# A change to a kernel

A Trainium2 kernel in raw Bass. Each change is traced through the code before it is run; then its result is given, and at the end why.

## The inputs

From the reference program:

~~~python
D_MODEL = 1024
BATCH = 1
SEQ = 1024
DEPTH = 2
DEC_BATCH = 8
DEC_SEQ = 1
PAST_LEN = 4096
PAGE_SIZE = 128
N_A_LAYERS = DEPTH // 2
N_B_LAYERS = DEPTH - N_A_LAYERS
HG_HEAD_K = 128
HG_HEADS = D_MODEL // HG_HEAD_K
HG_HEAD_V = D_MODEL // HG_HEADS
HG_KEY_DIM = HG_HEADS * HG_HEAD_K
HG_VAL_DIM = HG_HEADS * HG_HEAD_V
HG_CHUNK = 64
ATT_HEAD_DIM = 64
ATT_Q_HEADS = D_MODEL // ATT_HEAD_DIM
ATT_KV_HEADS = max(1, ATT_Q_HEADS // 8)
ATT_GROUP = ATT_Q_HEADS // ATT_KV_HEADS
ATT_Q_DIM = ATT_Q_HEADS * ATT_HEAD_DIM
WINDOW = 128
ATT_BLOCK = WINDOW
ROPE_THETA = 500000.0
ROT_DIM = ATT_HEAD_DIM // 4
NORM_EPS = 1e-6
MASK_VALUE = -1e30
kernel_name = 'yoco_hgrn2_swa_sink_decode_step'
F32 = jnp.float32
_drawn_inputs = setup_inputs
def setup_inputs(seed: int = 0) -> dict:
    key = jax.random.key(seed)
    ks = jax.random.split(key, 20)
    D = D_MODEL
    w_rows = min(WINDOW, PAST_LEN)
    a_in = 2 * HG_KEY_DIM + 2 * HG_VAL_DIM
    b_in = 2 * ATT_Q_DIM
    kv_out = 2 * ATT_KV_HEADS * ATT_HEAD_DIM
    nrm = jax.random.normal
    return {
        'x_prompt': nrm(ks[0], (BATCH, SEQ, D), F32),
        'x_sample': nrm(ks[1], (DEC_BATCH, DEC_SEQ, D), F32),
        'state_hgrn': 0.5 * nrm(ks[2], (N_A_LAYERS, DEC_BATCH, HG_HEADS, HG_HEAD_K, HG_HEAD_V), F32),
        'cache_k_win': nrm(ks[3], (DEC_BATCH, w_rows, ATT_KV_HEADS, ATT_HEAD_DIM), F32),
        'cache_v_win': nrm(ks[4], (DEC_BATCH, w_rows, ATT_KV_HEADS, ATT_HEAD_DIM), F32),
        'a_norm': 1.0 + 0.05 * nrm(ks[5], (N_A_LAYERS, D), F32),
        'a_w_in': nrm(ks[6], (N_A_LAYERS, D, a_in), F32) * D ** -0.5,
        'a_lb_logits': nrm(ks[7], (N_A_LAYERS, HG_KEY_DIM), F32),
        'a_gnorm': 1.0 + 0.05 * nrm(ks[8], (N_A_LAYERS, HG_HEAD_V), F32),
        'a_w_out': nrm(ks[9], (N_A_LAYERS, HG_VAL_DIM, D), F32) * HG_VAL_DIM ** -0.5,
        'kv_norm': 1.0 + 0.05 * nrm(ks[10], (D,), F32),
        'w_kv': nrm(ks[11], (D, kv_out), F32) * D ** -0.5,
        'b_norm': 1.0 + 0.05 * nrm(ks[12], (N_B_LAYERS, D), F32),
        'b_w_in': nrm(ks[13], (N_B_LAYERS, D, b_in), F32) * D ** -0.5,
        'b_sinks': nrm(ks[14], (N_B_LAYERS, ATT_Q_HEADS), F32),
        'b_w_out': nrm(ks[15], (N_B_LAYERS, ATT_Q_DIM, D), F32) * ATT_Q_DIM ** -0.5,
        'final_norm': 1.0 + 0.05 * nrm(ks[16], (D,), F32),
    }
def setup_inputs(seed=0):
    import zlib
    import numpy as np
    out = dict(_drawn_inputs(seed))
    spreads = {}
    factors = {'b_norm': 8.0, 'b_sinks': 8.0}
    for name, (base, spread) in spreads.items():
        noise = np.random.default_rng([zlib.crc32(name.encode()), seed]).standard_normal(out[name].shape)
        drawn = base * np.exp(spread * noise) if base else spread * noise
        out[name] = __import__('jax').numpy.asarray(drawn.astype(out[name].dtype))
    for name, factor in factors.items():
        out[name] = (out[name] * factor).astype(out[name].dtype)
    return out
~~~

## The kernel

This version passes the check below. Parts that the changes do not touch are left out, as marked.

~~~python
from contextlib import ExitStack
import concourse.bass as bass
from concourse import mybir
D = 1024
P = 128
KT = D // P
SEQ, DEC = 1024, 8
T = SEQ + DEC
NU = 3
TU = T // NU
TQ = T // 4
HEADS = 8
NC = SEQ // P
# ... lines 14 to 27 left out
NBLK = N_B3 + KT
HK = KT // 2
NQ = 4 * NC
# ... lines 31 to 36 stand in the diff
    if 0 <= tail < HEADS:
        slots[0] += [("O0", tail, "act"), ("O1", tail, "act"), ("OS", tail, "act")]
    if 0 <= rec < HEADS:
        slots[0] += [(f"D{i}", rec, "dve") for i in range(NC // 2)]
# ... lines 41 to 51 left out
GROUPS = [g for it in range(HEADS + 2) for g in turn_groups(it)]
# ... lines 53 to 60 left out
NBANK_R = 5
def unit_bank(u):
    if u < 2 * NU:
        return u
    if u // NU == N_KV + 1:
        return (4, 5, 0)[u % NU]
    return u % (2 if NU * N_B2 <= u < NU * (N_BO + KT) else 3)
# ... lines 68 to 84 left out
def build(nc, ctx, ins, outs):
# ... lines 86 to 88 left out
    x_d, w_d, gain_d, lbl_d, st_d, lmask_d, imask_d, ident_d, cs_d, amask_d, smask_d, sink_d, sinks_d, kc_d, vc_d, xt_d, xs_d = ins
# ... lines 90 to 110 left out
    WR = sb("WR", [P, 3, KT, P], fp32)
    WH, WL = sb("WH", [P, 3, KT, P], fp32r), sb("WL", [P, 3, KT, P], fp32r)
    RB = sb("RB", [P, T], fp32)
    ones = sb("ones", [P, P], fp32)
    ident = sb("ident", [P, P], fp32)
    gain = sb("gain", [P, 5, KT], fp32)
    eps = sb("eps", [P, 1], fp32)
# ... lines 118 to 120 left out
    RAWF, RAWQ, RAWV = (sb(n, [P, T], fp32, ra) for n in ("RAWF", "RAWQ", "RAWV"))
# ... lines 122 to 137 left out
    lmask = sb("lmask", [P, NL, P // 2], u8, ra)
    imask = sb("imask", [P, P], u8, ra)
    lbw = sb("lbw", [P, 4, HEADS], fp32, ra)
# ... lines 141 to 147 stand in the diff
    SG = (VD, VK)
    RESO = (sb("RESO0", [P, T], fp32, r1), sb("RESO1", [P, T], fp32, r3))
    SQ1 = sb("SQ1", [P, T], fp32, r2)
# ... lines 151 to 187 left out
    SQ = sb("SQ", [P, 2, TU], fp32, re_)
    SQA = sb("SQA", [P, T], fp32, re_)
    G = [ctx.enter_context(nc.psum_tensor(f"G{i}", [P, 512], fp32)) for i in range(3)]
    R = [ctx.enter_context(nc.psum_tensor(f"R{i}", [P, 512], fp32)) for i in range(NBANK_R)]
    U = [*G, *R[2:5]]
    RP = (R[3], R[4], R[0])
    def sem(name):
        return ctx.enter_context(nc.semaphore(name))
    const_in = sem("const_in")
    masks_in = sem("masks_in")
    lbl_exp = sem("lbl_exp")
# ... lines 199 to 204 stand in the diff
    rstd_done = sem("rstd_done")
    spread = sem("spread")
    rb_done = sem("rb_done")
    raw_in0 = sem("raw_in0")
    raw_in1 = sem("raw_in1")
    raw_in2 = sem("raw_in2")
    gained = sem("gained")
    hi_done = sem("hi_done")
    lo_pool = sem("lo_pool")
    lo_dve = sem("lo_dve")
    unit_done = sem("unit_done")
    unit_read = sem("unit_read")
# ... lines 217 to 244 left out
    setup_dve = sem("setup_dve")
# ... lines 246 to 252 left out
    res_in1 = sem("res_in1")
    h1_out0 = sem("h1_out0")
# ... lines 255 to 262 stand in the diff
    k_out = sem("k_out")
    kb_done = sem("kb_done")
# ... lines 265 to 305 left out
    gated = sem("gated")
    raw_half = [sem(f"raw_half{i}") for i in range(6)]
# ... lines 308 to 315 stand in the diff
    slice_hi = sem("slice_hi")
    slice_lo = sem("slice_lo")
# ... lines 318 to 325 left out
    raw_in = (raw_in0, raw_in1, raw_in2)
# ... lines 327 to 330 left out
    def seg(i):
        return slice(i * TU, (i + 1) * TU)
# ... lines 333 to 343 left out
    def lo_value(n):
        return (lo_pool, n + 1) if n < N_KV else (lo_dve, n - N_KV + 1)
# ... lines 346 to 364 left out
    def res_tile(u):
        return RES[u % 6 // 3][:, seg(u % 3)]
# ... lines 367 to 375 left out
    def _(sp):
        def load_weights(n):
            if n >= 3:
                sp.wait_ge(*lo_value(n - 3))
            sp.dma_start(WR[:, n % 3], w_d[n]).then_inc(raw_in[n % 3], 16)
        def load_half(h):
# ... lines 382 to 400 stand in the diff
                sp.wait_ge(group_done, group_value(r - 1, "OS"))
            sp.dma_start(SS[:], st_d[r]).then_inc(ss_in, 16)
# ... lines 403 to 408 left out
        load_weights(3)
        load_weights(4)
        def sample_values(r):
            sp.wait_ge(unit_read, 9 * r + 9)
            sp.dma_start(vs_d[r], RAWV[:, SEQ:T]).then_inc(vs_out, 16)
# ... lines 414 to 436 left out
        for it in range(HEADS + 1):
# ... lines 438 to 463 left out
        def first_residual(m):
            if m >= 2:
                sp.wait_ge(unit_read, NU * (N_AO + m - 2) + 3)
# ... lines 467 to 475 left out
        for m in range(KT):
            load_weights(N_AO + 3 + m)
            sp.wait_ge(unit_read, NU * (N_AO + m) + 3)
# ... lines 479 to 493 left out
        def store_gate(g):
            j, i = divmod(g, NU)
            sp.wait_ge(gate_silu, g + 1)
            sp.dma_start(sg_d[:, j, seg(i)], EV2[:, seg(i)]).then_inc(sg_out[i], 16)
# ... lines 498 to 512 left out
        def second_residual(u):
# ... lines 514 to 518 left out
            if u >= 6:
                sp.wait_ge(unit_read, out_unit(0, 0, 0) + u - 5)
            sp.dma_start(res_tile(u), h1_d[:, m, seg(i)]).then_inc(seg_res[u % 6], 16)
        def store_output(i, m):
            sp.wait_ge(y_done, KT * i + m + 1)
            sp.dma_start(y_d[:, m, seg(i)], H1[:, m, seg(i)]).then_inc(y_out, 16)
# ... lines 525 to 556 left out
    def _(pool):
# ... lines 558 to 562 left out
        def rest_part(n):
            pool.wait_ge(hi_done, n + 1)
            nc.gpsimd.tensor_tensor(WL[:, n % 3], WR[:, n % 3], WH[:, n % 3].bitcast(fp32), ALU.subtract
                                    ).then_inc(lo_pool, 1)
        def prepare(n):
            if n < N_KV:
                rest_part(n)
            elif n < N_BO:
                gain_weights(n, GAIN_KV if n < N_B1 else GAIN_B)
        def products(r):
# ... lines 573 to 576 left out
            for l in range(NL):
# ... lines 578 to 581 left out
                nc.gpsimd.tensor_tensor(dst, decay(l, 0), decay(l, 1), ALU.mult).then_inc(fp_step, 1)
            nc.gpsimd.tensor_copy(DECC[:, r % 2, NC:], FG[:, SEQ:T]).then_inc(fp_done, 1)
        def update_k(r, l):
# ... lines 585 to 591 left out
            nc.gpsimd.tensor_tensor(low, low, decay(l, 1).unsqueeze(2).broadcast_to([P, SEQ // (2 * h), h]), ALU.mult
                                    ).then_inc(upd_k, 1)
        def decode_parts(r):
            pool.wait_ge(ss_in, 16 * (r + 1))
# ... lines 596 to 608 stand in the diff
                if slot == 0:
                    products(r)
                if slot < NL:
# ... lines 612 to 614 left out
        for n in range(N_G + 5, N_AO + 2):
            prepare(n)
# ... lines 617 to 624 left out
        def gate_product(g):
            i = g % NU
            pool.wait_ge(gate_sig, g + 1)
            nc.gpsimd.tensor_tensor(EV2[:, seg(i)], EV2[:, seg(i)], EV[:, seg(i)], ALU.mult).then_inc(gate_silu, 1)
        def normalise(q):
# ... lines 630 to 632 left out
            nc.gpsimd.tensor_tensor(sp_, sp_, small[:, q % 2, 4, :].unsqueeze(2).broadcast_to(
                [P, 4, keys.stop - keys.start]), ALU.mult).then_inc(p_done, 1)
# ... lines 635 to 661 left out
        for i in range(NU):
            for m in range(KT if i < NU - 1 else KT - 1):
                u = KT * i + m
                pool.wait_ge(sq2_done, u + 1)
                if m == 0:
                    ins = nc.gpsimd.tensor_copy(SQA[:, seg(i)], SQ[:, u % 2])
                else:
                    pool.wait_ge(sq2_added, u)
                    ins = nc.gpsimd.tensor_tensor(SQA[:, seg(i)], SQA[:, seg(i)], SQ[:, u % 2], ALU.add)
                ins.then_inc(sq2_added, 1)
        pool.wait_ge(rb2_done, NU + 1)
        for m in range(6, KT):
            pool.wait_ge(y_gain, m - 5)
# ... lines 675 to 680 stand in the diff
            link[0] += 1
            ins.then_inc(act_link, 1)
            act.wait_ge(act_link, link[0])
        def prepare(n):
            if n >= NBLK:
                return
            if N_KV <= n < N_BO:
                act.wait_ge(gained, n - N_KV + 1)
            else:
                act.wait_ge(raw_in[n % 3], 16 * (n // 3 + 1))
            if n >= 3:
                act.wait_ge(unit_done, NU * n - 6)
            nc.scalar.activation(WH[:, n % 3], WR[:, n % 3], ACT.Copy).then_inc(hi_done, 1)
        def prepare_half(h):
            act.wait_ge(raw_half[h % 6], 16 * (h // 6 + 1))
            if h < 6:
                act.wait_ge(unit_done, NU * (N_B2 + 3 + h // 2))
            elif h < KT:
# ... lines 699 to 701 left out
            else:
                act.wait_ge(unit_done, out_unit(0, 2, h - KT) + 1)
            nc.scalar.activation(half_tile(WH, WXH, h), raw_tile(h), ACT.Copy).then_inc(hi_done, 1)
        def gates(h):
            act.wait_ge(unit_read, 9 * h + 3)
# ... lines 707 to 709 left out
                act.wait_ge(upd_k, NL * (h - 1) + 1)
                act.wait_ge(fp_done, h)
# ... lines 712 to 718 stand in the diff
            chained(nc.scalar.activation(K[h % 2][:], RAWF[:], ACT.Sigmoid, scale=-1.0))
            nc.scalar.activation(K[h % 2][:], K[h % 2][:], ACT.Copy, scale=lb2[:, h, 1:2]).then_inc(k_done, 1)
        def query_gate(h):
            act.wait_ge(unit_read, 9 * h + 6)
# ... lines 723 to 728 left out
            nc.scalar.activation(QDEC[:, h % 2], RAWQ[:, SEQ:T], ACT.Sigmoid)
            nc.scalar.activation(QM[:, :, 0:32], RAWQ[:, 0:SEQ].rearrange("p (c w) -> p c w", w=32), ACT.Sigmoid
# ... lines 731 to 737 left out
        def copy_head(p):
            for name, cols in (("O0", half(0)), ("O1", half(1))):
                act.wait_ge(group_done, group_value(p, name))
                nc.scalar.activation(A[:, p, cols], bank(p, name)[:], ACT.Copy).then_inc(read_act, 1)
# ... lines 742 to 744 left out
            nc.scalar.activation(OSR[:], bank(p, "OS")[:, 0:2 * P], ACT.Copy).then_inc(read_act, 1)
# ... lines 746 to 753 left out
        def norm_head(m):
# ... lines 755 to 757 left out
            nc.scalar.activation(RNQ[:], bank(m, "N")[:, 0:TQ], ACT.Ln, scale=1.0 / P, bias=eps[:]).then_inc(read_act, 1)
            act.wait_ge(read_act, READ_COUNT["N", m])
            nc.scalar.activation(RNQ[:], RNQ[:], ACT.Exp, scale=-0.5).then_inc(rn_done, 1)
        def gate_sigmoid(m):
            act.wait_ge(unit_read, GATE_UNITS * 3 + NU * m + 3)
            if m < 2:
                act.wait_ge(ss_done, HEADS)
# ... lines 765 to 790 stand in the diff
        act.wait_ge(spread, 3)
        nc.scalar.activation(RB[:, SEQ:T], R[0][:, 0:DEC], ACT.Copy).then_inc(rb_done, 1)
        nc.scalar.preload_act_table_set("sigmoid_and_others")
        for it in range(HEADS + 1):
            p, r = it - 2, it - 1
            for slot in range(9):
                if slot % 3 == 0 and (it or slot):
                    prepare(3 * it + slot // 3 + 2)
# ... lines 799 to 819 left out
        def cut_output(k):
            act.wait_ge(g_done, k + 1)
            nc.scalar.activation(GR[:, GAT[k], :], A[:, k, :], ACT.Copy).then_inc(cut_hi, 1)
# ... lines 823 to 834 left out
        prepare(N_AO)
# ... lines 836 to 838 left out
        prepare(N_AO + 1)
# ... lines 840 to 843 left out
        def square(m, n, base, sq):
            act.wait_ge(unit_read, NU * n + 3)
            if m:
# ... lines 847 to 857 stand in the diff
            act.wait_ge(unit_read, NU * (N_AO + m) + 3)
            nc.scalar.activation(XL[:, m, :], H1[:, m, :], ACT.Copy).then_inc(cut_hi, 1)
            square(m, N_AO + m, 0, SQ1)
        prepare(N_KV + 2)
        rms(1)
        prepare(N_KV + 3)
        act.wait_ge(k_rot, 1)
        nc.scalar.activation(KNEG[:], KE[:, 0:SEQ], ACT.Copy, scale=-1.0).then_inc(kb_done, 1)
        for i in range(2):
            act.wait_ge(v_turned, i + 1)
            nc.scalar.activation(VP[:, 4 * i:4 * i + 4], R[3 + i][:].rearrange("p (c w) -> p c w", c=4), ACT.Copy
                                 ).then_inc(vp_done, 1)
        def gate_softplus(n, i):
            g = gate_unit(n, i)
            act.wait_ge(unit_read, NU * n + i + 1)
# ... lines 873 to 876 left out
            nc.scalar.activation(EV2[:, seg(i)], EV2[:, seg(i)], ACT.Ln, bias=1.0).then_inc(gate_soft, 1)
        def gate_exponential(g):
            act.wait_ge(gate_log, g + 1)
            nc.scalar.activation(EV2[:, seg(g % NU)], EV2[:, seg(g % NU)], ACT.Exp).then_inc(gate_sig, 1)
# ... lines 881 to 886 left out
        for j in range(HP):
            for i in range(NU):
                if i == 1:
                    prepare(N_BQ + j + 2)
                act.wait_ge(unit_done, NU * (N_BQ + j) + i + 1)
                if j:
                    act.wait_ge(q_shuffled, j)
                nc.scalar.activation(KE[:, seg(i)], G[i][:, 0:TU], ACT.Copy).then_inc(q_raw, 1)
        def exponentials(q):
# ... lines 896 to 898 left out
            for i in range(4):
                nc.scalar.activation(SP_[q % 2][:, i, keys], SP_[q % 2][:, i, keys], ACT.Exp, bias=sm[:, 0, i:i + 1],
                                     scale=-1.0, accum_out=sm[:, 2, i:i + 1])
            act.wait_ge(m_ready, q + 1)
            nc.scalar.activation(sm[:, 3, :], sm[:, 1, :], ACT.Exp).then_inc(p_exp, 1)
        def copy_early(q):
# ... lines 905 to 908 left out
            nc.scalar.activation(PT[:, 0, keys], R[2][:, keys], ACT.Copy).then_inc(pt_early, 1)
        def cut_slice(q):
            act.wait_ge(gated, q + 1)
            act.wait_ge(unit_done, NU * N_BO)
            nc.scalar.activation(pair(XL, q), pair(A, q), ACT.Copy).then_inc(slice_hi, 1)
        for s in range(-3, NQ + 1):
# ... lines 915 to 928 left out
            if 15 <= s < 18:
                i = s - 15
                act.wait_ge(unit_done, NU * (N_BO - 1) + i + 1)
                act.wait_ge(gated, (11, 14, 16)[i])
                act.wait_ge(d_gated, 1)
                nc.scalar.activation(XL[:, 0:HK, seg(i)], A[:, 0:HK, seg(i)], ACT.Copy).then_inc(tile_hi, 1)
            if s == 22:
                act.wait_ge(d_gated, 2)
                nc.scalar.activation(XL[:, HK:HP, SEQ:T], A[:, HK:HP, SEQ:T], ACT.Copy).then_inc(dec_hi, 1)
# ... lines 938 to 944 left out
                exponentials(s + 2)
        for h in range(KT, 2 * KT):
# ... lines 947 to 955 stand in the diff
                act.wait_ge(rb2_done, NU)
                nc.scalar.activation(RB[:, seg(i)], RB[:, seg(i)], ACT.Exp, scale=-0.5).then_inc(rb2_done, 1)
        for i in range(NU):
            for m in range(KT):
                u = KT * i + m
                act.wait_ge(unit_read, out_unit(1, i, m) + 1)
                if u >= 2:
                    act.wait_ge(sq2_added, u - 1)
                nc.scalar.activation(SQ[:, u % 2], H1[:, m, seg(i)], ACT.Square).then_inc(sq2_done, 1)
                if i == 2 and m >= 6:
                    act.wait_ge(sq2_done, u + 1)
                    nc.scalar.activation(H1[:, m, seg(i)], H1[:, m, seg(i)], ACT.Copy, scale=gain[:, GAIN_F, m:m + 1]
# ... lines 968 to 971 left out
        for m in range(6, KT):
            act.wait_ge(y_pool, m - 5)
            act.dma_start(y_d[:, m, seg(2)], H1[:, m, seg(2)]).then_inc(y_out, 16)
    @block.vector
    def _(dve):
        def rest_part(n):
            dve.wait_ge(hi_done, n + 1)
            nc.vector.tensor_tensor(WL[:, n % 3], WR[:, n % 3], WH[:, n % 3].bitcast(fp32), ALU.subtract
                                    ).then_inc(lo_dve, 1)
        def prepare_half(h):
            dve.wait_ge(hi_done, N_BO + h + 1)
            nc.vector.tensor_tensor(half_tile(WL, WXL, h), raw_tile(h), half_tile(WH, WXH, h).bitcast(fp32), ALU.subtract
                                    ).then_inc(lo_dve, 1)
        def evacuate(u, i, dst):
            dve.wait_ge(unit_done, u + 1)
            nc.vector.tensor_tensor(dst[:, seg(i)], U[unit_bank(u)][:, 0:TU], RB[:, seg(i)], ALU.mult).then_inc(unit_read, 1)
# ... lines 988 to 992 left out
        def merge_diagonal(r, i):
            b = bank(r, f"D{i}")[:, 0:2 * 192].rearrange("p (c v w) -> p c v w", c=2, v=4)
            at = AT[:, 2 * i:2 * i + 2].rearrange("p c (v w) -> p c v w", v=4)
            dve.wait_ge(group_done, group_value(r, f"D{i}"))
            if READ_COUNT[f"D{i}", r] > 2:
                dve.wait_ge(read_dve, READ_COUNT[f"D{i}", r] - 2)
            nc.vector.copy_predicated(at, imask[:].rearrange("p (v w) -> p v w", v=4).unsqueeze(1).broadcast_to([P, 2, 4, 32]),
                                      b[:, :, :, 0:32]).then_inc(read_dve, 1)
            dve.wait_ge(read_dve, READ_COUNT[f"D{i}", r] - 1)
# ... lines 1002 to 1027 left out
        def first_query(r):
            dve.wait_ge(f_done, r + 1)
            dve.wait_ge(q_done, r + 1)
            if r:
                dve.wait_ge(group_done, group_value(r - 1, "O1"))
            odd = QM[:, :, 32:48]
            gates = FG[:, 0:SEQ].rearrange("p (c n two) -> p c n two", n=16, two=2)
            nc.vector.tensor_tensor(odd, QM[:, :, 1:32:2], gates[:, :, :, 1], ALU.mult).then_inc(q1_done, 1)
            qu = QU[:].rearrange("p (c n two) -> p c n two", n=16, two=2)
            nc.vector.tensor_tensor(qu[:, :, :, 0], QM[:, :, 0:32:2], gates[:, :, :, 0], ALU.mult)
            dve.wait_ge(q1_done, r + 1)
            nc.vector.tensor_tensor(qu[:, :, :, 1], odd, gates[:, :, :, 0], ALU.mult).then_inc(upd_q, 1)
# ... lines 1040 to 1048 left out
        def apply_query_gate(h):
            dve.wait_ge(q_sig, h + 1)
            dve.wait_ge(unit_read, 9 * h + 6)
# ... lines 1052 to 1054 left out
            nc.vector.tensor_tensor(QM[:, :, 0:32], QM[:, :, 0:32], RAWQ[:, 0:SEQ].rearrange("p (c w) -> p c w", w=32),
                                    ALU.mult).then_inc(q_done, 1)
        def decode_state(r):
            for i in range(2):
                dve.wait_ge(vd_in, 16 * (r + 1))
                dve.wait_ge(k_done, r + 1)
                nc.vector.tensor_tensor(VK[:, half(i)].rearrange("p (e b) -> p e b", b=DEC),
                                        VD[:, half(i)].rearrange("p (e b) -> p e b", b=DEC),
                                        K[r % 2][:, SEQ:T].unsqueeze(1).broadcast_to([P, 64, DEC]),
                                        ALU.mult).then_inc(ss_prod, 1)
# ... lines 1065 to 1069 left out
        def chunk_states(r):
# ... lines 1071 to 1073 left out
            for c in range(NC):
# ... lines 1075 to 1079 left out
                else:
                    dve.wait_ge(st_step, NC * r + c)
                    ins = nc.vector.scalar_tensor_tensor(ST[:, c, :], ST[:, c - 1, :], DECC[:, r % 2, c:c + 1], ps,
                                                         ALU.mult, ALU.add)
                ins.then_inc(st_step, 1)
        def apply_norm(m):
            dve.wait_ge(rn_in, 16 * (m + 1))
            nc.vector.scalar_tensor_tensor(A[:, m, :], A[:, m, :], gain[:, GAIN_O, m:m + 1], RN[:], ALU.mult, ALU.mult
                                           ).then_inc(norm_done, 1)
        def apply_gate(m):
            dve.wait_ge(g_sig, m + 1)
            nc.vector.tensor_tensor(SG[m % 2][:], SG[m % 2][:], GT[m][:], ALU.mult).then_inc(g_silu, 1)
# ... lines 1092 to 1100 stand in the diff
        for k in range(KT):
            g = gain[:, GAIN_A, k:k + 1]
            dve.wait_ge(x_hi_act, k + 1)
            nc.vector.scalar_tensor_tensor(XL[:, k, :], A[:, k, :], g, XH[:, k, :].bitcast(fp32), ALU.mult, ALU.subtract
# ... lines 1105 to 1111 stand in the diff
                                           op0=ALU.mult, op1=ALU.add, accum_out=SUM[:, c:c + 1]).then_inc(sq_done, 1)
        nc.vector.memset(AT[:], 0.0).then_inc(setup_dve, 1)
        dve.wait_ge(lbl_exp, 1)
        nc.vector.reciprocal(lbw[:, 2], lbw[:, 1]).then_inc(lb_done, 1)
        dve.wait_ge(lb_done, 1)
        nc.vector.tensor_tensor(lbw[:, 3], lbw[:, 1], lbw[:, 2], ALU.mult).then_inc(lb_done, 1)
        dve.wait_ge(lb_done, 2)
        nc.vector.tensor_tensor(lb2[:, :, 0], lbw[:, 3], lbw[:, 3], ALU.subtract).then_inc(lb_done, 1)
        dve.wait_ge(lb_done, 3)
# ... lines 1121 to 1127 stand in the diff
                j, i = divmod(slot, 3)
                if slot == 0 and it:
                    dve.wait_ge(k_done, it)
                if slot == 3 and it:
                    dve.wait_ge(q_done, it)
                if slot == 6 and it:
# ... lines 1134 to 1143 stand in the diff
                        update_q(r, slot)
                        merge_level(r, slot)
                    if slot == 8:
# ... lines 1147 to 1195 left out
        def prepare(n):
            if N_KV <= n < NBLK:
                rest_part(n)
        def add_residual(m, i):
            u = NU * (N_AO + m) + i
            dve.wait_ge(unit_done, u + 1)
            dve.wait_ge((res_in0, res_in1)[m % 2], 16 * (m // 2 + 1))
            nc.vector.tensor_tensor(H1[:, m, seg(i)], G[i][:, 0:TU], RESO[m % 2][:, seg(i)], ALU.add
                                    ).then_inc(unit_read, 1)
# ... lines 1205 to 1224 left out
        dve.wait_ge(unit_read, NU * N_KV + 3)
# ... lines 1226 to 1234 left out
        dve.wait_ge(unit_read, NU * N_B1)
# ... lines 1236 to 1239 left out
        def gate_raw2(n, i):
# ... lines 1241 to 1244 left out
            dve.wait_ge(unit_done, u + 1)
            nc.vector.tensor_tensor(EV[:, seg(i)], G[unit_bank(u)][:, 0:TU], RB[:, seg(i)], ALU.mult
                                    ).then_inc(unit_read, 1)
# ... lines 1248 to 1252 left out
        for j in range(BG_FIRST):
            for i in range(NU):
# ... lines 1255 to 1257 left out
                if j == 0 and i == 0:
                    dve.wait_ge(v_turned, 3)
                    nc.vector.tensor_copy(VN[:], R[2][0:DEC, 0:P]).then_inc(vn_done, 1)
                gate_minimum(NU * j + i)
            if j == 0:
                for c in range(2):
                    nc.vector.scalar_tensor_tensor(CS[:, c], CS[:, c], 0.125, RB[:], ALU.mult, ALU.mult).then_inc(cs_done, 1)
        dve.wait_ge(cs_done, 2)
        for j in range(HP):
            for i in range(NU):
# ... lines 1268 to 1270 left out
                nc.vector.tensor_tensor(A[:, j, seg(i)], G[i][:, 0:TU], CS[:, 0, seg(i)], ALU.mult).then_inc(unit_read, 1)
# ... lines 1272 to 1275 left out
            nc.vector.tensor_tensor(KE2[:], KE2[:], CS[:, 1], ALU.mult).then_inc(q_sin, 1)
            dve.wait_ge(q_sin, j + 1)
            dve.wait_ge(unit_read, NU * (N_BQ + j) + 3)
# ... lines 1279 to 1302 left out
        def copy_late(q):
# ... lines 1304 to 1307 left out
            nc.vector.tensor_copy(PT[:, 1, keys], R[3][:, keys]).then_inc(pt_late, 1)
        def gate_output(q):
# ... lines 1310 to 1318 left out
            nc.vector.tensor_tensor(pair(A, q), R[4][:, 0:2 * P].rearrange("p (j w) -> p j w", j=2), SGR[:, q % 2],
                                    ALU.mult).then_inc(gated, 1)
        def first_half(t):
            u = out_unit(0, 0, 0) + t
            i, m = divmod(t, KT)
            dve.wait_ge(unit_done, u + 1)
            dve.wait_ge(seg_res[t % 6], 16 * (t // 6 + 1))
            nc.vector.tensor_tensor(H1[:, m, seg(i)], G[unit_bank(u)][:, 0:TU], res_tile(t), ALU.add
                                    ).then_inc(unit_read, 1)
        def second_half(i, m):
            u = out_unit(1, i, m)
            dve.wait_ge(unit_done, u + 1)
            nc.vector.tensor_tensor(H1[:, m, seg(i)], G[unit_bank(u)][:, 0:TU], H1[:, m, seg(i)], ALU.add
                                    ).then_inc(unit_read, 1)
        def outputs(i, m):
            dve.wait_ge(rb2_done, i + 1)
            nc.vector.scalar_tensor_tensor(H1[:, m, seg(i)], H1[:, m, seg(i)], gain[:, GAIN_F, m:m + 1], RP[i][:, 0:TU],
                                           ALU.mult, ALU.mult).then_inc(y_done, 1)
        def sample_gates(a, b, turn):
            dve.wait_ge(sgd_in, 16 * turn)
            dve.wait_ge(d_done, 1)
            nc.vector.tensor_tensor(A[:, a:b, SEQ:T], A[:, a:b, SEQ:T], SGD[:, a:b], ALU.mult).then_inc(d_gated, 1)
        for s in range(-3, NQ + 1):
# ... lines 1342 to 1369 left out
            if s == 2:
                dve.wait_ge(d_scores, 1)
                nc.vector.tensor_copy(SST[:], G[2][:, 0:P])
                nc.vector.tensor_tensor(SSN[:, P:], G[2][:, P:P + DEC], smask[:], ALU.add).then_inc(d_copied, 1)
# ... lines 1374 to 1380 left out
            if s == 6:
# ... lines 1382 to 1384 left out
                nc.vector.tensor_scalar(SSN[:], SSN[:], dsm[:, 4:5], None, ALU.mult).then_inc(d_prob, 1)
            if s == 8:
                dve.wait_ge(d_ptur, 1)
                nc.vector.tensor_copy(PST[:], G[2][:, 0:P])
                nc.vector.tensor_copy(PSN[:], G[2][0:DEC, P:2 * P]).then_inc(d_pcop, 1)
# ... lines 1390 to 1422 left out
    def _(pe):
        def streams(n, k):
            if n < N_AO:
                return XH[:, k, :], XL[:, k, :]
            if n < N_KV:
# ... lines 1428 to 1434 stand in the diff
        def product(n, i, k, p):
            xh, xl = streams(n, k)
            w, x = ((WH, xh), (WH, xl), (WL, xh))[p]
            return nc.tensor.matmul(U[unit_bank(NU * n + i)][:, 0:TU], w[:, n % 3, k, :], x[:, seg(i)],
# ... lines 1439 to 1444 stand in the diff
            ins.then_inc(unit_done, 1)
        opened = [0]
        def open_group(r, name):
# ... lines 1448 to 1450 left out
            if g >= NBANK_R:
                before, of, _ = GROUPS[g - NBANK_R]
                pe.wait_ge(*read_value(of, before))
            else:
                pe.wait_ge(rb_done, 3)
                pe.wait_ge(unit_read, 2 * NU)
# ... lines 1457 to 1519 left out
        def head_sums(m):
            pe.wait_ge(sqn_done, m + 1)
            b = open_group(m, "N")
            for v in range(4):
                ins = nc.tensor.matmul(b[32 * v:32 * v + 32, 0:TQ], ones[:, 0:32], SQN[:, TQ * v:TQ * (v + 1)],
                                       start=True, stop=True)
            ins.then_inc(group_done, 1)
        def spread_scale():
            pe.wait_ge(rstd_done, 1)
            pe.wait_ge(masks_in, 16 * 3)
            for c in range(NC):
                ins = nc.tensor.matmul(R[c // 4][:, (c % 4) * P:(c % 4 + 1) * P], RSTD[:, c:c + 1].broadcast_to([P, P]),
                                       ident[:], start=True, stop=True)
                if c % 4 == 3:
                    ins.then_inc(spread, 1)
            pe.wait_ge(rb_done, 1)
# ... lines 1536 to 1544 stand in the diff
                pe.wait_ge(*lo_value(0))
            if k:
                for i in range(NU):
                    product(0, i, k - 1, 2)
            pe.wait_ge(x_lo, k + 1)
            for i in range(NU):
                product(0, i, k, 1)
        for i in range(NU):
            product(0, i, KT - 1, 2).then_inc(unit_done, 1)
# ... lines 1554 to 1560 stand in the diff
                if slot == 0 and p >= 0:
                    head_output(p)
                if r >= 0:
# ... lines 1564 to 1567 left out
                    if slot == 2:
                        pe.wait_ge(unit_read, 9 * r + 9)
                        transposed(r, "VT", RAWV)
# ... lines 1571 to 1591 left out
        def chase(n, ready, done, sums=None):
            for k in range(KT):
# ... lines 1594 to 1596 left out
                for i in range(NU):
                    if k == 0:
                        start_unit(n, i)
                    for p in range(3):
                        ins = product(n, i, k, p)
                    if k == KT - 1:
                        ins.then_inc(unit_done, 1)
        def stream_sums():
# ... lines 1605 to 1611 stand in the diff
        chase(N_KV, cut_lo, KT, stream_sums)
        block_units(N_KV + 1)
        unit(N_B1, 0)
        pe.wait_ge(unit_read, NU * N_B1)
        for i in range(2):
            for c in range(4):
                ins = nc.tensor.transpose(R[3 + i][:, c * P:(c + 1) * P], RES[0][:, (4 * i + c) * P:(4 * i + c + 1) * P],
# ... lines 1619 to 1621 left out
        nc.tensor.transpose(R[2][0:DEC, 0:P], RES[0][:, SEQ:T], ident[:]).then_inc(v_turned, 1)
# ... lines 1623 to 1647 left out
        def turn(q):
# ... lines 1649 to 1688 left out
        def gates_part(a, b):
            for t in range(a, b):
# ... lines 1691 to 1695 left out
                if w == 23:
                    ins.then_inc(unit_done, 1)
        def output_product(f, i, m, w):
            u, h = out_unit(f, i, m), KT * f + m
            k, p = divmod(w, 3)
            if w == 0:
                pe.wait_ge(*lo_value(N_BO + h))
                pe.wait_ge(unit_read, BEFORE[u] + 1)
            wh, wl = half_tile(WH, WXH, h), half_tile(WL, WXL, h)
            xh, xl = XL[:, HK * f + k, seg(i)], AR[:, HK * f + k, seg(i)]
            wt, x = ((wh, xh), (wh, xl), (wl, xh))[p]
            return nc.tensor.matmul(G[unit_bank(u)][:, 0:TU], wt[:, k, :], x, start=(w == 0), stop=(w == 11))
        def output_part(a, b):
            for t in range(a, b):
# ... lines 1710 to 1714 left out
                if w == 11:
                    ins.then_inc(unit_done, 1)
        def segment_sums(i):
            last = i == NU - 1
            pe.wait_ge(sq2_added, KT * (i + 1) - last)
            ins = nc.tensor.matmul(R[i][:, 0:TU], ones[:], SQA[:, seg(i)], start=True, stop=not last)
# ... lines 1721 to 1727 stand in the diff
            if s >= 0:
                turn(s)
# ... lines 1730 to 1737 left out
            if s == 1:
                pe.wait_ge(d_qs, 1)
                pe.wait_ge(cache_in, 32)
                pe.wait_ge(unit_read, NU * N_B2)
                for b in range(DEC):
                    nc.tensor.matmul(G[2][:, 16 * b:16 * b + 16], RES[0][:, b * P:(b + 1) * P],
# ... lines 1744 to 1746 left out
            if s == 3:
                pe.wait_ge(d_copied, 1)
                pe.wait_ge(vn_done, 1)
                nc.tensor.transpose(G[2][:, 2 * P:3 * P], SST[:], ident[:]).then_inc(d_turned, 1)
            if s == 7:
                pe.wait_ge(d_prob, 1)
                nc.tensor.transpose(G[2][:, 0:P], SSN[:, 0:P], ident[:])
                nc.tensor.transpose(G[2][0:DEC, P:2 * P], SSN[:, P:], ident[:]).then_inc(d_ptur, 1)
# ... lines 1755 to 1764 left out
        for i, ready in enumerate((11, 14, 16)):
            pe.wait_ge(slice_lo, ready)
            for m in range(KT):
# ... lines 1768 to 1771 left out
                ins.then_inc(unit_done, 1)
# ... lines 1773 to 1827 left out
    ins = [nc.dram_tensor(k, a.shape, mybir.dt.from_np(a.dtype), kind="ExternalInput").ap() for k, a in arrays.items()]
# ... lines 1829 to 1836 left out
~~~

## The check

Each version is built for the chip and then run in the instruction-level simulator with its race detector on. The run must end, and the outputs must be finite and agree with the reference within bounds. A version can fail by a data race, a semaphore race, a deadlock, NaN or inf, wrong values, a read of memory that it has not written, or a refusal by the build. The simulator fills memory that was never written with NaN and refuses most reads of bytes that still belong to an earlier tile. The race detector takes semaphore waits and drains, with what follows from them, as order. Queue order serves between TensorE's matmuls and transposes, except in the row-tile case below; on another engine it does not order a compute instruction's write after an earlier compute instruction's read, whatever the distance. It also counts as data races, when nothing orders them, two engines on one PSUM bank and 32-partition quadrant, reads included; two matmuls from different row tiles of one tiling mode into one bank and quadrant; and two Pool instructions in which different Q7 cores both read or both write the same 16 partitions, the cores being counted from each operand's start partition. A wait on an engine's compute instruction covers its earlier compute instructions. Most reads of SBUF or PSUM bytes last written under another tensor's name are refused, padding included.

## Change 1, to the kernel above

~~~diff
--- before.py
+++ after.py
@@ -31,6 +31,7 @@
 Q_TWO = 11
 GAIN_A, GAIN_O, GAIN_KV, GAIN_B, GAIN_F = range(5)
 GATE_UNITS = NU * HEADS
+WARM = 14
 def turn_groups(it):
     slots = [[] for _ in range(9)]
     tail, rec = it - 2, it - 1
@@ -141,7 +142,7 @@
     lb2 = sb("lb2", [P, HEADS, 2], fp32, ra)
     XT = (K[1], VD, VK, KTT, FP, FG, QU, VH[:].rearrange("p c w -> p (c w)"))
     XS = ST[0:DEC].rearrange("p c w -> p (c w)")
-    SUM, RSTD = RAWF[:, 0:NC + 1], RAWF[:, 32:32 + NC + 1]
+    SUM, RSTD = RAWV[:, 0:NC + 1], RAWV[:, 32:32 + NC + 1]
     SQN, RN = K[0], FG
     GT = (RAWF, RAWQ, RAWV, G3, K[0], FG, FP, KTT)
     GAT = (0, 1, 2, 7, 3, 4, 5, 6)
@@ -199,6 +200,8 @@
     lb_done = sem("lb_done")
     xt_in = [sem(f"xt_in{c}") for c in range(NC)]
     lbl_in = sem("lbl_in")
+    first_in = sem("first_in")
+    first_hi = sem("first_hi")
     x_hi_act = sem("x_hi_act")
     x_lo = sem("x_lo")
     sq_done = sem("sq_done")
@@ -255,8 +258,8 @@
     h1_out1 = sem("h1_out1")
     sq1_done = sem("sq1_done")
     sq1_added = sem("sq1_added")
-    sums1_done = sem("sums1_done")
-    ln1_done = sem("ln1_done")
+    sums_done = sem("sums_done")
+    ln_done = sem("ln_done")
     rb1_done = sem("rb1_done")
     const2_in = sem("const2_in")
     k_rot = sem("k_rot")
@@ -308,8 +311,6 @@
     seg_res = [sem(f"seg_res{i}") for i in range(6)]
     sq2_done = sem("sq2_done")
     sq2_added = sem("sq2_added")
-    sums2_done = sem("sums2_done")
-    ln2_done = sem("ln2_done")
     rb2_done = sem("rb2_done")
     tile_hi = sem("tile_hi")
     tile_lo = sem("tile_lo")
@@ -382,19 +383,21 @@
             sp.wait_ge(*lo_value(N_B2 + 2 + h // 2 if h < 6 else N_BO + h - 6))
             ks = slice(0, HK) if h < KT else slice(HK, KT)
             sp.dma_start(raw_tile(h), w_d[N_BO + h % KT][:, ks]).then_inc(raw_half[h % 6], 16)
-        sp.dma_start(gain[:], gain_d).then_inc(const_in, 16)
-        load_weights(0)
+        sp.dma_start(WR[:, 0, 0:2], w_d[0][:, 0:2]).then_inc(first_in, 16)
         for k in range(KT):
             sp.dma_start(A[:, k, :], x_d[:, k, :]).then_inc(x_in[k], 16)
+            if k == 0:
+                sp.dma_start(WR[:, 0, 2:KT], w_d[0][:, 2:KT]).then_inc(raw_in0, 16)
             if k == 3:
                 sp.dma_start(lbw[:, 0], lbl_d).then_inc(lbl_in, 16)
         load_weights(1)
         for c in range(NC):
+            if c == 6:
+                load_weights(2)
             sp.dma_start(XT[c][:, 0:D], xt_d[:, c]).then_inc(xt_in[c], 16)
         sp.dma_start(XS, xs_d).then_inc(xt_in[NC - 1], 16)
         for t, d in ((ident[:], ident_d), (lmask[:].rearrange("p l w -> p (l w)"), lmask_d), (imask[:], imask_d)):
             sp.dma_start(t, d).then_inc(masks_in, 16)
-        load_weights(2)
         def states(r):
             if r:
                 sp.wait_ge(sts_out, 16 * r)
@@ -596,13 +599,13 @@
             pool.wait_ge(fp_done, r + 1)
             nc.gpsimd.tensor_tensor(SS[:], SS[:], DECC[:, r % 2, NC:].unsqueeze(1).broadcast_to([P, P, DEC]), ALU.mult
                                     ).then_inc(ss_decayed, 1)
-        for n in range(2):
+        for n in range(3):
             rest_part(n)
         pool.wait_ge(masks_in, 16 * 3)
         for it in range(HEADS + 1):
             r = it - 1
             for slot in range(9):
-                if slot % 3 == 0:
+                if slot % 3 == 0 and (it or slot):
                     prepare(3 * it + slot // 3 + 2)
                 if r < 0:
                     continue
@@ -675,6 +678,7 @@
             nc.gpsimd.tensor_tensor(H1[:, m, seg(2)], H1[:, m, seg(2)], RB[:, seg(2)], ALU.mult).then_inc(y_pool, 1)
     @block.scalar
     def _(act):
+        act.dma_start(gain[:], gain_d).then_inc(const_in, 16)
         nc.scalar.preload_act_table_set("natural_log_exp_and_others")
         link = [0]
         def chained(ins):
@@ -712,7 +716,7 @@
             if h >= 2:
                 act.wait_ge(ss_prod, 2 * (h - 1))
                 act.wait_ge(group_done, group_value(h - 2, "T1"))
-            act.wait_ge(lb_done, 4)
+            act.wait_ge(lb_done, 5)
             chained(nc.scalar.activation(FG[:], RAWF[:], ACT.Sigmoid))
             nc.scalar.activation(FG[:], FG[:], ACT.Identity, scale=lb2[:, h, 1:2], bias=lb2[:, h, 0:1]
                                  ).then_inc(f_done, 1)
@@ -765,26 +769,30 @@
             else:
                 act.wait_ge(g_done, m - 1)
             nc.scalar.activation(SG[m % 2][:], GT[m][:], ACT.Sigmoid).then_inc(g_sig, 1)
-        prepare(0)
+        act.wait_ge(first_in, 16)
+        nc.scalar.activation(WH[:, 0, 0:2], WR[:, 0, 0:2], ACT.Copy).then_inc(first_hi, 1)
         act.wait_ge(const_in, 16)
         for k in range(KT):
             act.wait_ge(x_in[k], 16)
             nc.scalar.activation(XH[:, k, :], A[:, k, :], ACT.Copy, scale=gain[:, GAIN_A, k:k + 1]).then_inc(x_hi_act, 1)
+            if k == 0:
+                act.wait_ge(raw_in0, 16)
+                nc.scalar.activation(WH[:, 0, 2:KT], WR[:, 0, 2:KT], ACT.Copy).then_inc(hi_done, 1)
         prepare(1)
-        act.wait_ge(setup_dve, 1)
+        act.wait_ge(setup_dve, 2)
         for c in range(NC // 2):
             act.wait_ge(xt_in[c], 16)
             nc.scalar.activation(XT[c][:, 0:D], XT[c][:, 0:D], ACT.Square, accum_out=SUM[:, c:c + 1]).then_inc(sq_done, 1)
             if c == 2:
-                act.wait_ge(setup_dve, 2)
+                act.wait_ge(setup_dve, 3)
                 nc.scalar.activation(lbw[:, 1], lbw[:, 1], ACT.Exp).then_inc(lbl_exp, 1)
+        prepare(2)
         act.wait_ge(xt_in[NC - 1], 32)
         nc.scalar.activation(XS, XS, ACT.Square, accum_out=SUM[0:DEC, NC:NC + 1]).then_inc(sq_done, 1)
         act.wait_ge(sq_done, NC + 1)
         nc.scalar.activation(SUM, SUM, ACT.Ln, scale=1.0 / D, bias=eps[:]).then_inc(sq_done, 1)
         act.wait_ge(sq_done, NC + 2)
         nc.scalar.activation(RSTD, SUM, ACT.Exp, scale=-0.5).then_inc(rstd_done, 1)
-        prepare(2)
         for i in range(2):
             act.wait_ge(spread, i + 1)
             nc.scalar.activation(RB[:, half(i)], R[i][:], ACT.Copy).then_inc(rb_done, 1)
@@ -847,11 +855,11 @@
                 act.wait_ge(sq1_added, base + m)
             nc.scalar.activation(sq[:], H1[:, m, :], ACT.Square).then_inc(sq1_done, 1)
         def rms(turn):
-            act.wait_ge(sums1_done, turn)
+            act.wait_ge(sums_done, turn)
             for i in range(NU):
                 ins = nc.scalar.activation(RB[:, seg(i)], R[i][:, 0:TU], ACT.Ln, scale=1.0 / D, bias=eps[:])
-            ins.then_inc(ln1_done, 1)
-            act.wait_ge(ln1_done, turn)
+            ins.then_inc(ln_done, 1)
+            act.wait_ge(ln_done, turn)
             nc.scalar.activation(RB[:], RB[:], ACT.Exp, scale=-0.5).then_inc(rb1_done, 1)
         for m in range(KT):
             prepare(N_AO + m + 2)
@@ -947,9 +955,9 @@
             if half_step(h) > NQ:
                 prepare_half(h)
         def rms_segment(i):
-            act.wait_ge(sums2_done, i + 1)
-            nc.scalar.activation(RB[:, seg(i)], R[i][:, 0:TU], ACT.Ln, scale=1.0 / D, bias=eps[:]).then_inc(ln2_done, 1)
-            act.wait_ge(ln2_done, i + 1)
+            act.wait_ge(sums_done, i + 2)
+            nc.scalar.activation(RB[:, seg(i)], R[i][:, 0:TU], ACT.Ln, scale=1.0 / D, bias=eps[:]).then_inc(ln_done, 1)
+            act.wait_ge(ln_done, i + 2)
             act.wait_ge(gated, NQ)
             nc.scalar.activation(RP[i][:, 0:TU], RB[:, seg(i)], ACT.Exp, scale=-0.5).then_inc(rb2_done, 1)
             if i == NU - 1:
@@ -1092,9 +1100,9 @@
             dve.wait_ge(g_silu, m + 1)
             dve.wait_ge(norm_done, m + 1)
             nc.vector.tensor_tensor(A[:, m, :], A[:, m, :], SG[m % 2][:], ALU.mult).then_inc(g_done, 1)
+        nc.vector.memset(ones[:], 1.0).then_inc(setup_dve, 1)
         for b in R:
             nc.vector.memset(b[:], 0.0)
-        nc.vector.memset(ones[:], 1.0)
         nc.vector.memset(SUM, 1.0)
         nc.vector.memset(eps[:], EPS).then_inc(setup_dve, 1)
         dve.wait_ge(const_in, 16)
@@ -1105,7 +1113,10 @@
                                            ).then_inc(x_lo, 1)
         dve.wait_ge(lbl_in, 16)
         nc.vector.tensor_tensor(lbw[:, 1], lbw[:, 0], lbw[:, 0], ALU.subtract).then_inc(setup_dve, 1)
-        dve.wait_ge(setup_dve, 1)
+        for i in range(NU):
+            dve.wait_ge(unit_done, i + 1)
+            nc.vector.tensor_copy(RAWF[:, seg(i)], U[unit_bank(i)][:, 0:TU]).then_inc(unit_read, 1)
+        dve.wait_ge(setup_dve, 2)
         for c in range(NC // 2, NC):
             dve.wait_ge(xt_in[c], 32 if c == NC - 1 else 16)
             nc.vector.tensor_tensor_reduce(out=XT[c][:, 0:D], in0=XT[c][:, 0:D], in1=XT[c][:, 0:D], scale=1.0, scalar=0.0,
@@ -1121,7 +1132,7 @@
         nc.vector.tensor_scalar(lb2[:, :, 1], lb2[:, :, 0], -1.0, 1.0, ALU.mult, ALU.add).then_inc(lb_done, 1)
         dve.wait_ge(rb_done, 3)
         dve.wait_ge(masks_in, 16 * 3)
-        dve.wait_ge(setup_dve, 3)
+        dve.wait_ge(setup_dve, 4)
         for it in range(HEADS + 1):
             r = it - 1
             for slot in range(9):
@@ -1134,10 +1145,18 @@
                     dve.wait_ge(group_done, group_value(it - 1, "VT1"))
                 if slot == 8 and it:
                     dve.wait_ge(vs_out, 16 * it)
-                evacuate(9 * it + slot, i, (RAWF, RAWQ, RAWV)[j])
+                if slot == 0 and it == 1:
+                    first_query(0)
+                if slot == 0 and it == 0:
+                    dve.wait_ge(unit_read, NU)
+                    dve.wait_ge(lb_done, 4)
+                    nc.vector.tensor_tensor(RAWF[:], RAWF[:], RB[:], ALU.mult).then_inc(lb_done, 1)
+                elif slot >= NU or it:
+                    evacuate(9 * it + slot, i, (RAWF, RAWQ, RAWV)[j])
                 if r >= 0:
                     if slot == 0:
-                        first_query(r)
+                        if r:
+                            first_query(r)
                         for c in range(NC // 2):
                             merge_diagonal(r, c)
                     if 0 < slot < NL:
@@ -1428,7 +1447,9 @@
                 return GR[:, GAT[k], :], AR[:, k, :]
             return XL[:, k, :], XH[:, k, :]
         def start_unit(n, i):
-            if i == 0:
+            if i == 0 and n == 2:
+                pe.wait_ge(hi_done, n + 1)
+            elif i == 0:
                 pe.wait_ge(*lo_value(n))
             if BEFORE[NU * n + i] >= 0:
                 pe.wait_ge(unit_read, BEFORE[NU * n + i] + 1)
@@ -1439,6 +1460,15 @@
                                     start=(k == 0 and p == 0), stop=(k == KT - 1 and p == 2))
         def unit(n, i):
             start_unit(n, i)
+            if n == 2 and i == 0:
+                for k in range(KT):
+                    for p in range(2):
+                        product(n, i, k, p)
+                pe.wait_ge(*lo_value(n))
+                for k in range(KT - 1):
+                    product(n, i, k, 2)
+                product(n, i, KT - 1, 2).then_inc(unit_done, 1)
+                return
             for k in range(KT):
                 for p in range(3):
                     ins = product(n, i, k, p)
@@ -1536,9 +1566,14 @@
             nc.tensor.matmul(R[0][:, 0:DEC], RSTD[0:DEC, NC:NC + 1].broadcast_to([DEC, P]), ident[0:DEC, 0:DEC],
                              start=True, stop=True).then_inc(spread, 1)
         pe.wait_ge(setup_dve, 1)
-        pe.wait_ge(hi_done, 1)
+        for _ in range(WARM):
+            nc.tensor.matmul(G[2][:, 0:P], ones[:], ones[:], start=True, stop=True)
+        pe.wait_ge(setup_dve, 2)
+        pe.wait_ge(first_hi, 1)
         for k in range(KT):
             pe.wait_ge(x_hi_act, k + 1)
+            if k == 2:
+                pe.wait_ge(hi_done, 1)
             for i in range(NU):
                 product(0, i, k, 0)
             if k == 1:
@@ -1554,7 +1589,7 @@
         for it in range(HEADS + 1):
             p, r = it - 2, it - 1
             for slot in range(9):
-                if it == 0 and slot == 5:
+                if it == 0 and slot == 7:
                     spread_scale()
                 if it or slot >= NU:
                     unit(3 * it + slot // 3, slot % 3)
@@ -1605,7 +1640,7 @@
             pe.wait_ge(sq1_added, KT)
             for i in range(NU):
                 ins = nc.tensor.matmul(R[i][:, 0:TU], ones[:], SQA1[:, seg(i)], start=True, stop=True)
-            ins.then_inc(sums1_done, 1)
+            ins.then_inc(sums_done, 1)
         chase(N_AO, cut_lo, 0)
         for n in range(N_AO + 1, N_KV):
             block_units(n)
@@ -1721,7 +1756,7 @@
             if last:
                 pe.wait_ge(sq2_done, KT * (i + 1))
                 ins = nc.tensor.matmul(R[i][:, 0:TU], ones[:], SQ[:, (KT * i + KT - 1) % 2], start=False, stop=True)
-            ins.then_inc(sums2_done, 1)
+            ins.then_inc(sums_done, 1)
         for s in range(-3, NQ):
             if s >= 1:
                 values(s - 1)
~~~

### Trace

**Step 1. The hunks, in order.**
- `WARM = 14` is a new constant.
- `SUM`, `RSTD` move from RAWF to RAWV, columns 0:9 and 32:41.
- New semaphores are `first_in` and `first_hi`. `sums1_done`/`sums2_done` merge into `sums_done`, and `ln1_done`/`ln2_done` into `ln_done`. The total count is unchanged.
- SP: block 0 weights come in two DMAs (k 0:2 on `first_in`, 2:8 on `raw_in0`). `load_weights(2)` moves before xt chunk 6. The gain DMA moves to ACT.
- Pool: `rest_part(2)` moves before the masks wait.
- ACT: WH block 0 is cut in two parts, `prepare(2)` comes earlier, waits on `setup_dve` rise by one, and `lb_done` 4 becomes 5. The rms waits are renumbered.
- DVE: `ones` is set first with its own increment. Units 0..2 are copied raw into RAWF and multiplied by RB later. `first_query(0)` comes before `evacuate(9)`.
- PE: warm matmuls into G[2], `first_hi`, a split unit 6, and `spread_scale` at slot 7.

**Step 2. setup_dve.** Increments are now ones 1, eps 2, lbw subtract 3, AT memset 4, all on DVE. ACT waits 2 before writing SUM and 3 before the Exp of lbw[:,1]. DVE waits 2 before its accumulations and 4 before the loop. PE waits 1 for ones and 2 before block 0. The five R memsets sit between 1 and 2, so R[2..4] are clear before units 3..5. Each number matches its producer.

**Step 3. Warm matmuls.** They read `ones` after `setup_dve` 1 and write G[2][:, 0:128], 512 bytes of a 2 KiB bank. Does DVE touch that bank then? Its memsets cover only R. Unit 2 then starts in G[2] with `start=(k == 0 and p == 0)`, which clears the bits and overwrites. Both writers are TensorE, whose matmuls complete in program order (the Trainium skill, TensorE page).

**Step 4. Block 0 weights.** WH[:,0,0:2] is written after `first_in` 16 and increments `first_hi`. WH[:,0,2:8] is written after `raw_in0` 16 and increments `hi_done` to 1. PE uses k=0 and 1 under `first_hi`, and waits `hi_done` 1 at k==2. Does `rest_part(0)` read bytes covered only by `first_in`? Pool waits `hi_done` 1, a later ACT instruction behind ACT's own `first_in` wait, so both DMAs and both WH parts are covered. PE needs WL[:,0] at k=1 and waits `lo_value(0)`, lo_pool 1. The next load into slot 0, n=3, waits lo_pool 1 and brings `raw_in0` to 32; `prepare(3)` waits 16*(1+1)=32. The count agrees.

**Step 5. Gain DMA on ACT.** It is a plain copy, legal on that queue. `const_in` still gets 16, and both ACT and DVE wait 16 before reading gain.

**Step 6. Blocks 1 and 2 on ACT and Pool.** hi_done order stays 0, 1, 2. Pool's three `rest_part` calls give lo_pool 1, 2, 3, and `if slot % 3 == 0 and (it or slot)` drops only the old n=2 call. Slot 3 gives n=3. Can Pool be stuck on hi_done 3? ACT reaches `prepare(2)` after four xt squares, `setup_dve` 3 and `raw_in2` 16. The DVE increment to 3 precedes its new `unit_done` waits. No circle forms.

**Step 7. Raw copies.** PE ends block 0 with three products incrementing `unit_done` to 1, 2, 3 for G[0], G[1], G[2]. DVE waits i+1 and copies 344 columns to RAWF, with `unit_read` 1, 2, 3. Meanwhile PE writes later banks only, and units 3..5 use U[3..5], which are R[2..4]. Unit 6 has bank 6 % 3 = 0, the bank of unit 0, whose read is `unit_read` 1. How BEFORE is computed is left out. RAWF is not in XT and no longer holds SUM, so nothing live is overwritten.

**Step 8. Multiply in place.** At it=0, slot 0, DVE waits `unit_read` 3 and `lb_done` 4, after `rb_done` 3 at the head. It multiplies all 1032 columns and raises `lb_done` to 5. Slots 1 and 2 evacuate nothing, and slot 3 evacuates unit 3, so `unit_read` goes 4 next. Does gates(0), which waits only `unit_read` 3, now read unscaled data? Its first printed read of RAWF comes after `act.wait_ge(lb_done, 5)`. That closes it. For h=1 the wait `unit_read` 12 covers the evacuations of units 9..11.

**Step 9. SUM and RSTD in RAWV.** The first overwrite is `evacuate(6)` into RAWV[:,0:344]. PE must have read RSTD by then. DVE passed `rb_done` 3; ACT's third rb increment follows `spread` 3, attached to the last matmul reading RSTD. DVE's memset is ordered before ACT's accumulations by `setup_dve` 2. Ln over column 8 reads 1.0 on partitions 8..127 from the memset under the same name. Nothing is unwritten.

**Step 10. spread_scale at slot 7.** PE must finish unit 6 first. That needs hi_done 3, lo_pool 3 and `unit_read` 1, none of which needs `spread`. ACT then waits for `spread` only after issuing `prepare(2)` and RSTD. DVE's chunk sums come after three `unit_done` values that PE has already given. The chain is PE block 0, DVE copies, DVE sums, RSTD, spread, rb, DVE loop. Unit 7 needs `unit_read` 2 and unit 8 needs 3, both from the copies. There is no deadlock, where moving to slot 7 without raw copies would have made one. Spread uses R[0] and R[1], disjoint from R[2..4] and G. The 8-column write to R[0] waits `rb_done` 1.

**Step 11. Split unit 6.** Products p=0,1 for k 0..7 number 16, then 7 of p=2, then k=7 p=2 with stop and one increment. That is 24, with start on the first only. WL[:,2] is read after `lo_value(2)`. Units 7 and 8 follow that wait in the queue.

**Step 12. first_query(0) before evacuate(9).** It waits `f_done` 1 and `q_done` 1. DVE already waited `k_done` 1, and ACT issues f before k in the same gates call. q_done comes from DVE's own `apply_query_gate(0)`. The call site is left out, but between the old evacuate and the old first_query nothing is printed, so it lies earlier in the queue. It reads QM and FG and writes QM and QU; the evacuation writes RAWF only. The extra `unit_done` 10 wait protected none of these. For r≥1 the order is as before.

**Step 13. Merged sums.** `stream_sums` increments `sums_done` once (all from PE), and `rms(1)` waits 1. Segments i=0..2 then give 2, 3, 4 and wait i+2. `ln_done` runs 1, then 2, 3, 4, all on ACT. Could a segment's increment meet the wait for 1? Segment sums depend on sq2 work that ACT issues after rms(1). The body of `chase` that calls `sums` is partly left out; a single call fits the passing wait of 1.

**Step 14. Weighing.** No fault was found. The riskiest new access is gates(0) reading RAWF after `unit_read` 3 has been met by raw copies; `act.wait_ge(lb_done, 5)` closes it. Next is RSTD in RAWV, closed by `dve.wait_ge(rb_done, 3)`. What remains is a left-out wait on a renumbered semaphore. The forecast is that the version passes.

Verdict before the run: it passes the check (chance of passing: 88 in 100).

### Result

The version passed the check. It also gave the right result on a Trainium2 chip.

## Why change 1 passed

A near version failed with a data race:

~~~text
RaceCondition: Single-core race (core 0)
READ(WH_55) without proper synchronization with prior op WRITE(WH_55) which is Activation instruction #18, but this READ is only synchronized with Activation instructions through #12.
Prior Instruction I-1448 : ACT Activation wait:S[raw_in2]>=16 out=[dt.float32r@WH_55_set+2048:[[3072, 128], [1, 1024]]] in=[dt.float32@WR_54_set+2048:[[3072, 128], [1, 1024]], 0, 1, 0] func=ActivationFunctionType.Copy  update:S[hi_done]++1
[cut]
~~~

From that version to this one:

~~~diff
--- before.py
+++ after.py
@@ -600,5 +600,5 @@
             nc.gpsimd.tensor_tensor(SS[:], SS[:], DECC[:, r % 2, NC:].unsqueeze(1).broadcast_to([P, P, DEC]), ALU.mult
                                     ).then_inc(ss_decayed, 1)
-        for n in range(2):
+        for n in range(3):
             rest_part(n)
         pool.wait_ge(masks_in, 16 * 3)
@@ -606,5 +606,5 @@
             r = it - 1
             for slot in range(9):
-                if slot % 3 == 0:
+                if slot % 3 == 0 and (it or slot):
                     prepare(3 * it + slot // 3 + 2)
                 if r < 0:
@@ -1448,5 +1448,7 @@
             return XL[:, k, :], XH[:, k, :]
         def start_unit(n, i):
-            if i == 0 and n != 2:
+            if i == 0 and n == 2:
+                pe.wait_ge(hi_done, n + 1)
+            elif i == 0:
                 pe.wait_ge(*lo_value(n))
             if BEFORE[NU * n + i] >= 0:
~~~

The easiest break is unit 6, the first unit of block 2. Its first 16 products read only `WH[:, 2]`, so they may run before the low part exists, but they still need ACT's `prepare(2)`. The line that keeps this right is `pe.wait_ge(hi_done, n + 1)`, which is `hi_done` 3. `pe.wait_ge(*lo_value(n))` then covers the eight `WL` products, and units 7 and 8 follow it on the queue.

The near version had `if i == 0 and n != 2:`, which removed the low wait for n = 2 and put nothing in its place. The message names the write: the ACT Copy of 1024 elements at `WH_55_set+2048`, which waits `raw_in2` 16 and increments `hi_done`. That is block 2's high part. The reader is likely the first product of unit 6; the message shows no reading instruction, only that its order reached Activation #12, short of #18.

The deciding rule comes from the message and the code: a matmul must wait for the ACT write of its weights. The architecture page of the Trainium skill agrees that engines synchronize only through semaphores. The near version's two Pool differences order `rest_part(2)` and do not supply PE's missing wait.

The trace in hindsight. The forecast was right. Step 10 came nearest to the deciding point by listing `hi_done` 3 among unit 6's needs, but no step quoted the line in `start_unit` that supplies it. Step 11 named only the `WL` guard for the split unit, and step 14 put the chief risk at gates(0) reading RAWF. Steps 7, 12 and 13 rested partly on left-out lines: BEFORE's computation, the call site of `apply_query_gate(0)` and the body of `chase`. The pass settles those doubts for the simulator, and the right chip result agrees.

To carry over. When one combined wait is split so that early matmuls can start before the low part is ready, check that the high part they read gets its own wait, since the old low-part wait had covered both.
